# A change to a kernel

A Trainium2 kernel in Tile. Each change is traced through the code before it is run; then its result is given, and at the end why.

## The inputs

From the reference program:

~~~python
D_MODEL = 1024
BATCH = 1
SEQ = 1024
DEPTH = 1
HEAD_DIM = 64
NA_HEADS = 8
NB_HEADS = 8
NB_KV_HEADS = 2
GRID_W = 64
NA_KH_MAX = 8
NA_KW = 16
WIN = 128
BLOCK = 128
ROPE_THETA = 10000.0
D_FF = 2816
EPS = 1e-6
WIDTH_A = NA_HEADS * HEAD_DIM
WIDTH_BQ = NB_HEADS * HEAD_DIM
WIDTH_BKV = NB_KV_HEADS * HEAD_DIM
D_IN = 3 * WIDTH_A + WIDTH_BQ + 2 * WIDTH_BKV + 2 * D_MODEL
SPLITS = (WIDTH_A, 2 * WIDTH_A, 3 * WIDTH_A,
          3 * WIDTH_A + WIDTH_BQ,
          3 * WIDTH_A + WIDTH_BQ + WIDTH_BKV,
          3 * WIDTH_A + WIDTH_BQ + 2 * WIDTH_BKV,
          3 * WIDTH_A + WIDTH_BQ + 2 * WIDTH_BKV + D_MODEL)
kernel_name = "hybrid_natten_swa_gated_macaron"
_drawn_inputs = setup_inputs
def setup_inputs(seed: int = 0) -> dict:
    key = jax.random.key(seed)
    ks = jax.random.split(key, 20)
    f32 = jnp.float32
    def w(k, shape, fan_in):
        return jax.random.normal(k, shape, f32) * (fan_in ** -0.5)
    def gain(k, shape):
        return 1.0 + 0.02 * jax.random.normal(k, shape, f32)
    return {
        "x": jax.random.normal(ks[0], (BATCH, SEQ, D_MODEL), f32),
        "ffn1_norm": gain(ks[1], (DEPTH, D_MODEL)),
        "ffn1_w_gate": w(ks[2], (DEPTH, D_MODEL, D_FF), D_MODEL),
        "ffn1_w_up": w(ks[3], (DEPTH, D_MODEL, D_FF), D_MODEL),
        "ffn1_w_down": w(ks[4], (DEPTH, D_FF, D_MODEL), D_FF),
        "mix_norm": gain(ks[5], (DEPTH, D_MODEL)),
        "w_in": w(ks[6], (DEPTH, D_MODEL, D_IN), D_MODEL),
        "na_rpb": 0.1 * jax.random.normal(ks[7], (DEPTH, NA_HEADS, 2 * NA_KH_MAX - 1, 2 * NA_KW - 1), f32),
        "sink_logit": 0.5 * jax.random.normal(ks[8], (DEPTH, NB_HEADS), f32),
        "w_branch_a": w(ks[9], (DEPTH, WIDTH_A, D_MODEL), WIDTH_A),
        "w_branch_b": w(ks[10], (DEPTH, WIDTH_BQ, D_MODEL), WIDTH_BQ),
        "w_out": w(ks[11], (DEPTH, D_MODEL, D_MODEL), D_MODEL),
        "ffn2_norm": gain(ks[12], (DEPTH, D_MODEL)),
        "ffn2_w_gate": w(ks[13], (DEPTH, D_MODEL, D_FF), D_MODEL),
        "ffn2_w_up": w(ks[14], (DEPTH, D_MODEL, D_FF), D_MODEL),
        "ffn2_w_down": w(ks[15], (DEPTH, D_FF, D_MODEL), D_FF),
        "final_norm": gain(ks[16], (D_MODEL,)),
    }
def setup_inputs(seed=0):
    import zlib
    import numpy as np
    out = dict(_drawn_inputs(seed))
    spreads = {}
    factors = {'ffn1_norm': 6.131,
     'mix_norm': 8.0,
     'na_rpb': 7.705,
     'sink_logit': 8.0,
     'ffn2_norm': 7.302,
     'final_norm': 2.86}
    for name, (base, spread) in spreads.items():
        noise = np.random.default_rng([zlib.crc32(name.encode()), seed]).standard_normal(out[name].shape)
        drawn = base * np.exp(spread * noise) if base else spread * noise
        out[name] = __import__('jax').numpy.asarray(drawn.astype(out[name].dtype))
    for name, factor in factors.items():
        out[name] = (out[name] * factor).astype(out[name].dtype)
    return out
~~~

## The kernel

This version passes the check below. Parts that the changes do not touch are left out, as marked.

~~~python
from contextlib import ExitStack
import numpy as np
import concourse.bass as bass
import concourse.tile as tile
from concourse import mybir
from concourse.masks import make_identity
from concourse._compat import with_exitstack
F32 = mybir.dt.float32
F32R = mybir.dt.float32r
AF = mybir.ActivationFunctionType
ALU = mybir.AluOpType
P = 128
T = 1024
D = 1024
NC8 = D // P
NTT = T // P
FF = 2816
NF = FF // P
HD = 64
GW = 64
ROWS = T // GW
NEG = -1.0e30
BIG = 1.0e38
EPS = 1e-6
QA, KA, VA, QB, KVB, GA, GB = 0, 512, 1024, 1536, 2048, 2304, 3328
def f32v(ap):
    return ap.bitcast(F32)
@with_exitstack
def trunk_kernel(ctx, tc, x, xt, n1, wg1, wu1, wd1, nm, win, rpb, sink, wa, wb, wo,
# ... lines 30 to 33 left out
    const = ctx.enter_context(tc.tile_pool(name="const", bufs=1))
    main = ctx.enter_context(tc.tile_pool(name="main", bufs=1))
    ps = ctx.enter_context(tc.tile_pool(name="ps", bufs=4, space=bass.MemoryType.PSUM))
    dram = ctx.enter_context(tc.tile_pool(name="dram", bufs=1, space=bass.MemoryType.DRAM))
    uid = [0]
    def nm_(s):
        uid[0] += 1
        return f"{s}_{uid[0]}"
    ident = const.tile([P, P], F32, name="ident")
    make_identity(nc, ident)
    nhalf4 = const.tile([P, 4], F32, name="nhalf")
    nc.gpsimd.memset(nhalf4, -0.5)
    nhalf = nhalf4[:, 0:1]
    ar = {}
    fa = main.tile([P, 4096], F32, name="fa")
    fx = {}
    def new_fx(k, dt=F32):
        fx[k] = main.tile([P, 1024], dt, tag=f"fx{k}", bufs=1, name=nm_("fx"))
        return fx[k]
    def new_ar(g, dt=F32R):
        ar[g] = main.tile([P, 4, 1024], dt, tag=f"ar{g}", bufs=1, name=nm_("ar"))
        return ar[g]
    def slot(k):
        return ar[k // 4][:, k % 4, :]
    def bank(tag):
        return ps.tile([P, 512], F32, tag=tag, name=nm_(tag))
    def raw4():
        return main.tile([P, 1024], F32, tag="raw", bufs=4, name=nm_("raw"))
    def xs4():
        return main.tile([P, 1024], F32, tag="xs", bufs=2, name=nm_("xs"))
    def ws4():
        return main.tile([P, 1024], F32R, tag="ws", bufs=8, name=nm_("ws"))
    def split(dst_hi, dst_lo, src, eng=None):
        nc.scalar.copy(dst_hi, src)
        (eng or nc.vector).tensor_tensor(dst_lo, src, f32v(dst_hi), op=ALU.subtract)
    def load_split(h, l, src_ap, a, b, r=None, eng=None):
        n = a * b
        r = raw4() if r is None else r
        nc.sync.dma_start(r[:, :n].rearrange("p (a b) -> p a b", a=a), src_ap)
        split(h[:, :n], l[:, :n], r[:, :n], eng)
        return (h[:, :n].rearrange("p (a b) -> p a b", a=a), l[:, :n].rearrange("p (a b) -> p a b", a=a))
    def w_cols(w, c0, n=P):
        return w[:, c0:c0 + n].rearrange("(c p) f -> p c f", p=P)
    def load_w(w, c0, r=None, eng=None):
        return load_split(ws4(), ws4(), w_cols(w, c0), w.shape[0] // P, P, r, eng)
    def load_gain(g):
        gb = const.tile([P, 1152], F32, tag="gain", bufs=1, name=nm_("gain"))
        nc.sync.dma_start(gb[:, :D], g.partition_broadcast(P))
        return gb[:, :D]
    def normed(h, gb, xs=None, parts=1):
        xs = xs4() if xs is None else xs
        w = D // parts
        cols = [slice(i * w, (i + 1) * w) for i in range(parts)]
        st = const.tile([P, 4], F32, tag="st", bufs=4, name=nm_("st"))
        for i, c in enumerate(cols):
            nc.scalar.activation(xs[:, c], h[:, c], AF.Square, scale=D ** -0.5, accum_out=st[:, i:i + 1])
        if parts == 2:
            nc.gpsimd.tensor_tensor(st[:, 0:1], st[:, 0:1], st[:, 1:2], op=ALU.add)
        nc.gpsimd.tensor_scalar(st[:, 0:1], st[:, 0:1], EPS, None, op0=ALU.add)
        nc.gpsimd.tensor_tensor(st[:, 2:3], st[:, 0:1], nhalf, op=ALU.pow)
        for c in cols:
            nc.vector.scalar_tensor_tensor(out=xs[:, c], in0=h[:, c], scalar=st[:, 2:3], in1=gb[:, c],
                                           op0=ALU.mult, op1=ALU.mult)
        return xs
    def turned(xs):
        pts = []
        for half in range(2):
            pt = bank("d")
            for c in range(4):
                nc.tensor.transpose(pt[:, c * P:(c + 1) * P], xs[:, (half * 4 + c) * P:(half * 4 + c + 1) * P], ident)
            pts.append(pt.rearrange("p (c t) -> p c t", c=4))
        return pts
    def mm3(banks, first, last, lhs, rhs, **kw):
        for b, r in zip(banks, rhs):
            nc.tensor.matmul(b, lhs[0], r[0], start=first, stop=False, **kw)
        for b, r in zip(banks, rhs):
            nc.tensor.matmul(b, lhs[0], r[1], start=False, stop=False, **kw)
        for b, r in zip(banks, rhs):
            nc.tensor.matmul(b, lhs[1], r[0], start=False, stop=last, **kw)
    def drain(gen, n=1 << 30):
        for _ in range(n):
            if next(gen, gen) is gen:
                return
    def res(t):
        return fx[t] if t < 4 else fa[:, (t - 4) * 1024:(t - 3) * 1024]
    def transition(pre, gain, turn_tile, post, halves=1, ahead=2):
        h, xs = {}, {}
        n = NTT // halves
        for base in range(0, NTT, n):
            for t in (base, base + 1):
                h[t] = pre(t)
            xs[base] = normed(h.pop(base), gain)
            yield
            for t in range(base, base + n):
                for k in range(t + 2, t + 1 + ahead) if base and t == base else (t + (ahead if base else 2),):
                    if k < base + n:
                        h[k] = pre(k)
                if t + 1 < base + n:
                    xs[t + 1] = normed(h.pop(t + 1), gain)
                turn_tile(t, xs.pop(t))
                if t:
                    post(t - 1)
                yield
        post(NTT - 1)
    B11, B21, T2, T1, B22, T3, T4 = range(7)
    def rhs(o):
        return [ar[o][:, k:k + 2, :].rearrange("p a (b t) -> p (a b) t", b=2) for k in (0, 2)]
    kept = []
    def to_strassen(t, xs):
        pa, pb = turned(xs)
        tt = t % 4
        cols = slice(tt * P, (tt + 1) * P)
        def put(o, src, eng=None):
            h, l = rhs(o)
            split(h[:, :, cols], l[:, :, cols], src, eng)
        x11 = res(tt)[:, :512].rearrange("p (c t) -> p c t", c=4)
        x21 = res(tt)[:, 512:].rearrange("p (c t) -> p c t", c=4)
        if t < 4:
            put(B11, pa)
            put(B21, pb)
            nc.scalar.copy(x11, pa)
            nc.scalar.copy(x21, pb)
            return
        t1 = res(t)[:, :512].rearrange("p (c t) -> p c t", c=4)
        t2 = res(t)[:, 512:].rearrange("p (c t) -> p c t", c=4)
        nc.vector.tensor_tensor(t1, pa, x11, op=ALU.subtract)
        put(T1, t1)
        nc.vector.tensor_tensor(t2, pb, t1, op=ALU.subtract)
        put(T2, t2)
        put(B22, pb)
        nc.vector.tensor_tensor(x11, t2, x11, op=ALU.subtract)
        nc.vector.tensor_tensor(x21, x21, t2, op=ALU.subtract)
        if kept:
            x12 = main.tile([P, 512], F32, tag="s1", bufs=1, name=nm_("s1"))
            nc.scalar.copy(x12.rearrange("p (c t) -> p c t", c=4), pa)
            nc.sync.dma_start(kept[0][t - 4], x12)
    def strassen_rest():
        for o, k in ((T3, 0), (T4, 512)):
            h, l = rhs(o)
            for tt in range(4):
                cols = slice(tt * P, (tt + 1) * P)
                split(h[:, :, cols], l[:, :, cols], res(tt)[:, k:k + 512].rearrange("p (c t) -> p c t", c=4))
    NP = NF // 2
    PRODUCTS = ("P1", "P2", "P5", "P6", "P7", "P3", "P4")
    RIGHT = dict(P1=B11, P2=B21, P6=T2, P5=T1, P7=T3, P3=B22, P4=T4)
    def products(src, n, after, at_end, extra, ring, by_hand=False, order=PRODUCTS):
        seq = [(i, p, m) for i in range(n) for p in order for m in range(2)]
        early = [(i, p, m) for i in (range(2, 5) if by_hand else range(3)) for p in ("P1", "P2") for m in range(2)]
        if by_hand:
            early = [(i, p, m) for p in ("P2", "P1") for i in range(2) for m in range(2)] + early
        shared = (2, 3, 4) if by_hand else (2,)
        seq = early + [s for s in seq if s not in early]
        raws, ahead, lhs, snap, bks = {}, {}, {}, [{} for _ in range(n)], [{} for _ in range(n)]
        nraw, nsn = [0], [0]
        def raw_slot():
            r = nraw[0] % (4 + len(extra))
            nraw[0] += 1
            return res(extra[r - 4]) if r >= 4 else raw4()
        def sn(kept=False):
            if kept:
                return main.tile([P, 512], F32, tag="hs", bufs=6, name=nm_("hs"))
            k = ring[nsn[0] % len(ring)]
            nsn[0] += 1
            return res(k // 2)[:, k % 2 * 512:k % 2 * 512 + 512]
        def load(i, m, half, k=None):
            if k is not None:
                nraw[0] = k
            r = raws[i, m, half] = raw_slot()
            fetch(r, i, m, half)
        def load_ahead(i):
            for m in range(2):
                ahead[i, m] = main.tile([P, 1024], F32, tag="ws", bufs=8, name=nm_("ahead"))
                fetch(ahead[i, m], i, m, 0)
        def load_early(i, m, r, part):
            if i:
                ahead[i, m] = r
                fetch(r, i, m, 0)
            else:
                if (0, m, 0) not in raws:
                    raws[0, m, 0] = raw_slot()
                fetch(raws[0, m, 0], i, m, 0, slice(4 * part, 4 * part + 4))
        def fetch(r, i, m, half, part=slice(0, NC8)):
            nc.sync.dma_start(r.rearrange("p (c f) -> p c f", f=P)[:, part], src(i, m, half)[:, part])
        def pieces(q):
            i, p, m = seq[q]
            if i and (i, p, m) in early:
                a = ahead[i, m][:, 512 if p == "P2" else 0:][:, :512]
                todo = {}
            else:
                for half in range(1 if by_hand and (i, p, m) in early else 2):
                    if (i, m, half) not in raws:
                        load(i, m, half)
                r1, r2 = raws[i, m, 0], raws.get((i, m, 1))
                a11, a12, a21, a22 = [None if r is None else r[:, k:k + 512] for r in (r1, r2) for k in (0, 512)]
                a = dict(P1=a11, P2=a12, P6=a11, P7=a21, P3=a12, P4=a22).get(p)
                if p == "P5":
                    a = main.tile([P, 512], F32, tag="s1", bufs=1, name=nm_("s1"))
                todo = dict(P5=dict(a=(a, a21, a22, ALU.add), b=(a21, a11, a21, ALU.subtract), c=(a11, a, a11, ALU.subtract)),
                            P3=dict(a=(a12, a12, a11, ALU.subtract))).get(p, {})
            w = []
            def hi():
                w.append(ws4())
                nc.scalar.copy(w[0][:, :512], a)
            def lo():
                nc.vector.tensor_tensor(w[0][:, 512:], a, f32v(w[0][:, :512]), op=ALU.subtract)
                lhs[q] = w[0]
            def op(d, x, y, o):
                nc.vector.tensor_tensor(d, x, y, op=o)
            return {k: (lambda t=todo[k]: op(*t)) if k in todo else dict(hi=hi, lo=lo)[k]
                    for k in ("a", "hi", "lo", "b", "c") if k in todo or len(k) == 2}
        def prep(q):
            if q < len(seq):
                for f in pieces(q).values():
                    f()
        def multiply(q):
            i, p, m = seq[q]
            w = lhs.pop(q)
            h, l = rhs(RIGHT[p])
            first = p in ("P1", "P2", "P5")
            if p in ("P1", "P6", "P7", "P4"):
                if i in shared and p == "P6":
                    first = True
                if first:
                    bks[i]["W", m] = bank("d" if i in shared and p == "P1" else "g")
                b = bks[i]["W", m]
            elif p == "P2":
                if i in shared:
                    bks[i]["X", m] = bks[i]["W", m]
                    first = False
                else:
                    bks[i]["X", m] = bank("d" if i or by_hand else "g")
                b = bks[i]["X", m]
            else:
                if p == "P5":
                    bks[i]["Y", m] = bank("d")
                b = bks[i]["Y", m]
# ... lines 270 to 275 left out
        def prep_until(n):
            while done[0] < min(n, len(seq)):
                prep(done[0])
                done[0] += 1
        begun, ended, half_done = [0], [0], {}
        def finish(q):
            if q not in half_done:
                half_done[q] = after(*seq[q], bks[seq[q][0]], snap[seq[q][0]], sn)
            return half_done[q] or iter(())
        def run():
            while begun[0] < len(seq):
                q = begun[0]
                begun[0] += 1
                prep_until(q + (1 if q < 4 else 2 if q < len(early) else 6 if by_hand and seq[q][0] <= 4 else 8))
                yield from multiply(q)
                while ended[0] < begun[0]:
                    drain(finish(ended[0]))
                    at_end(len(seq) - 1 - ended[0])
                    ended[0] += 1
        def hand_over(n):
            done[0] = begun[0] = n
            nraw[0] = 7
        return load, prep_until, run(), load_ahead, lambda *k: pieces(seq.index(k)), \
            (lambda *k: multiply(seq.index(k)), lambda *k: finish(seq.index(k))), hand_over, load_early
    def behind(prods):
        run, load_ahead = prods[2:4]
        def post(t):
            if t >= 3:
                drain(run, 10)
            if t in (3, 4):
                load_ahead(t - 2)
        return post
    def hidden(wg, wu, at_end, ring=(8, 9, 10, 11), by_hand=False):
        shared = (2, 3, 4) if by_hand else (2,)
        rooms = {}
        def room(i, key, m, sn):
            if not by_hand or i < 2 or (i, key) == (2, "P1"):
                return sn(True)
            if (i, key) not in rooms:
                rooms[i, key] = f32v(ws4()) if i == 4 else xs4() if key == "11" else \
                    const.tile([P, 1152], F32, tag="gain", bufs=1, name=nm_("kept"))
            return rooms[i, key][:, m * 512:m * 512 + 512]
        def put(i, p, src):
            nc.gpsimd.dma_start(hid[PRODUCTS.index(p), i], src)
        def after(i, p, m, bks, snap, sn):
            p1 = snap.get(("P1", m))
            if by_hand and i < 2 and p == "P2":
                c = snap["11", m] = room(i, "11", m, sn)
                nc.vector.tensor_tensor(c, bks["X", m], rms["row"], op=ALU.mult)
            elif by_hand and i < 2 and p == "P1":
                c = snap["11", m]
# ... lines 327 to 391 left out
    def pair_slots(s):
        return slot(s), slot(s + 1)
    def load_pair(dst, src, eng=None):
        r = raw4()
        nc.sync.dma_start(r, src)
        split(dst[0], dst[1], r, eng)
    SOURCE = dict(P1="B11", P2="B21", P5="B11", P6="B11", P3="B22", P7="B12", P4="B21")
    class Down:
        ORDER = ("P2", "P1", "P5", "P6", "P3", "P7", "P4")
        def __init__(self, n, w, scale, place, left=None, dram=None, loads={}, ring=(22, 24, 26), shift=0):
            self.n, self.w, self.scale, self.place, self.left, self.dram, self.loads = n, w, scale, place, left, dram, loads
            self.seq = [(k, p) for k in self.ORDER for p in range(n)]
            self.dk = [k for k in self.ORDER if k in dram]
            self.nd = (n + 1) // 2
            self.raw, self.nraw, self.done, self.ent, self.tiles, self.loaded = {}, 0, 0, {}, {}, {}
            self.TAIL = min(n, 5)
            self.ring, self.shift, self.RING = ring, shift, 4 + len(ring)
            self.W = self.Y = None
        def blocks(self, name, p, n=1):
            g, k = self.place[name][p]
            while n > 1 and self.place[name][p + n - 1] != (g, k + n - 1):
                n -= 1
            if g not in self.tiles:
                t = xs4() if isinstance(g, str) else new_ar(g, F32).rearrange("p a f -> p (a f)")
                self.tiles[g] = t.rearrange("p (c f) -> p c f", f=512)
            return self.tiles[g][:, k:k + n, :]
        def load_blocks(self, name, n=None):
            p = self.loaded.get(name, 0)
            n = self.n if n is None else min(self.n, p + n)
            while p < n:
                dst = self.blocks(name, p, min(2, n - p))
                r0 = p + (self.n if name[1] == "2" else 0)
                c0 = 512 if name[2] == "2" else 0
                k = dst.shape[1]
                nc.sync.dma_start(dst, self.w[r0 * P:(r0 + k) * P, c0:c0 + 512].rearrange("(c p) f -> p c f", p=P))
                p += k
            self.loaded[name] = n
        def load_left(self, upto):
            while self.nraw <= min(upto, len(self.dk) * self.nd - 1):
                k, a = divmod(self.nraw, self.nd)
                n = min(2, self.n - 2 * a)
                r = self.raw[self.nraw] = raw4()[:, :n * 512].rearrange("p (c f) -> p c f", f=512)
                nc.sync.dma_start(r, self.dram[self.dk[k]][2 * a:2 * a + n].rearrange("c p f -> p c f"))
                self.nraw += 1
# ... lines 436 to 457 left out
        def prep_until(self, n):
            while self.done < min(n, len(self.seq)):
                self.prep(self.done)
                self.done += 1
        def at_end(self, n):
            if n == 10:
                self.load_blocks("B11")
            elif n == 7:
                self.load_left(2)
            elif n == 6:
                self.load_blocks("B21")
            elif n in (4, 2, 0):
                self.prep_until(4 - n // 2)
        def multiply(self, e, j):
            k, p = self.seq[e]
            s, t = self.ent[e]
            b = (self.W if k in ("P1", "P6", "P7", "P4") else self.Y)[j]
            js = slice(j * P, (j + 1) * P)
            mm3([b], p == 0 and k in ("P1", "P2", "P5"), p == self.n - 1, (s[:, js], s[:, 512:][:, js]),
                [(t[:, :512], t[:, 512:])], skip_group_check=True)
        def evict(self, k, j):
            w = k in ("P1", "P6", "P7", "P4")
            t = j + (4 if k in ("P5", "P7", "P4") else 0)
            n = 1 if k in ("P5", "P6", "P7", "P3") else 0
            sl = res(t)[:, n * 512:(n + 1) * 512]
            nc.vector.scalar_tensor_tensor(out=sl, in0=(self.W if w else self.Y)[j], scalar=self.scale, in1=sl,
                                           op0=ALU.mult, op1=ALU.add)
# ... lines 485 to 501 left out
        def tail(self, j):
            for e in range(len(self.seq) - self.TAIL, len(self.seq)):
                self.multiply(e, j)
            self.evict("P4", j)
        def into(self, tr, prods):
            last, done = len(self.seq) - self.RING, 0
            first = min(5 * self.n, last - 1) if self.n > self.RING else last - 1
            for e in self.run():
                for g in {first: (0, 1), last: (2, 3, 4, 6)}.get(e, ()) if self.n > self.RING else {last: range(7)}.get(e, ()):
                    if ar[g].dtype != F32R:
                        new_ar(g)
                if done < 5 and e >= first:
                    next(tr)
                    done += 1
                if e >= last:
                    prods[1](min(8, 2 * (e - last + 1)))
            drain(tr)
    def down_ffn(wd, src):
        place = {n: [divmod(h0 + p, 8) for p in range(NP)] for n, h0 in (("B11", 0), ("B22", NP), ("B21", NP + 7), ("B12", 2 * NP + 7))}
        place["B22"][7:] = [(f"xs{k // 2}", k % 2) for k in range(4)]
        loads = {}
        for t in range(NTT):
            loads.setdefault(2 + t, []).append(lambda d, t=t: nc.sync.dma_start(res(t), src(t)))
        for name, e0 in (("B12", 8), ("B22", 19)):
            for a in range((NP + 1) // 2):
                loads.setdefault(e0 + a, []).append(lambda d, name=name: d.load_blocks(name, 2))
        return Down(NP, wd, 0.5, place, dram={k: hid[i] for i, k in enumerate(PRODUCTS)}, loads=loads)
    hid = dram.tile([len(PRODUCTS), NP, P, 512], F32, name="hid")
# ... lines 530 to 535 left out
    e_d = dram.tile([8, 8, 31, 24], F32, name="e_d")
    bias_d = dram.tile([8, P, 384], F32, name="bias_d")
# ... lines 538 to 544 left out
    def behind_ffn1(n):
        down.at_end(n)
        if n <= 60 and spread:
            nc.sync.dma_start(*spread.pop(0))
    hg = hidden(wg1, wu1, behind_ffn1, (8, 10, 9, 11), by_hand=True)
    LOADS = """
# ... lines 551 to 553 left out
    TABLE = """
# ... lines 555 to 578 left out
        mm:P6.0.1 a:P3.0.0 x:P6.0.0 hi:P4.0.0 lo:T3.3 mm:P6.0.1 hi:P3.0.0 a:P3.0.1 mm:P6.0.1 lo:T4.0 hi:P3.0.1
        mm:P7.0.0 t:4.3 load:1.0.1 x:P6.0.1 mm:P7.0.0 hi:P4.0.1 lo:P3.0.1 mm:P7.0.0 hi:T4.3 t:4.2 load:1.0.0 mm:P7.0.0
        lo:T4.3 hi:T4.2 mm:P7.0.1 lo:P3.0.0 load:1.1.0 mm:P7.0.1 lo:T4.2 mm:P7.0.1 lo:P4.0.1 mm:P7.0.1 x:P7.0.0
        mm:P3.0.0 lo:T4.1 x:P7.0.0 mm:P3.0.0 x:P7.0.1 mm:P3.0.0 x:P1.0.1 mm:P3.0.0 x:P2.4.1 mm:P3.0.1 lo:P4.0.0
        mm:P3.0.1 x:P7.0.1 x:P1.1.1 mm:P3.0.1 mm:P3.0.1 x:P1.1.0 mm:P4.0.0 x:P1.1.0 mm:P4.0.0 x:P1.1.1 mm:P4.0.0
        mm:P4.0.0 mm:P4.0.1 mm:P4.0.1 mm:P4.0.1 mm:P4.0.1
    """
    def keep_busy(n):
        b = bank("g")
        for i in range(n):
            k = i % 4 * P
            nc.tensor.transpose(b[:, k:k + P], ident, ident)
    def first_stage():
        load, _, _, _, pieces, (multiply, finish), hand_over, load_early = hg
        n1c = const.tile([P, NC8], F32, name="n1c")
        ones = const.tile([P, 1], F32, name="ones")
        nc.gpsimd.memset(ones, 1.0)
        nc.scalar.dma_start(n1c, n1)
        nc.scalar.activation(ones, ones, AF.Silu)
        nc.gpsimd.memset(ones, 1.0)
        toks, early = new_ar(4, F32), [new_ar(g, F32) for g in (5, 6)]
        for token in LOADS.split():
# ... lines 601 to 603 left out
            if op == "x":
                cols = slice(512 * a[1], 512 * a[1] + 512) if len(a) > 1 else slice(0, 1024)
                nc.sync.dma_start(res(t)[:, cols], xt[t][:, cols])
            elif op == "k":
                nc.sync.dma_start(toks[:, t - 4], x2[t])
            elif op == "h":
                load(0, t, 1, 2 + t)
            else:
                k = 2 * (t - 1) + a[1]
                load_early(t, a[1], early[k // 4][:, k % 4] if t else None, a[-1])
        room = [xs4(), xs4()]
        sq = [room[k // 2][:, k % 2 * 512:k % 2 * 512 + 512] for k in range(4)]
        place = (0, 1, 2, 3, 1, 2, 3, 1)
        sums = {1: (0, 1), 2: (0, 2), 3: (0, 3), 4: (0, 1), 5: (0, 2), 6: (3, 1)}
        st = [[const.tile([P, 4], F32, tag="st", bufs=4, name=nm_("st")) for _ in range(2)] for _ in range(2)]
        mean, r, pc, mm = [], [None, None], {}, {}
        def block(c, h, n):
            k = n if h else c % 2
            return res(4 + c if h else 2 * n + c // 2)[:, k * 512:k * 512 + 512]
        RIGHTS = dict(B11=B11, B21=B21, B22=B22, T1=T1, T2=T2, T3=T3, T4=T4)
        BLOCKS = dict(B11=(0, 0), B21=(0, 1), B22=(1, 1), T1=(1, 0), T2=(1, 1), T3=(0, 0), T4=(0, 1))
        def do(op, a):
            if op == "square":
                n, c = int(a[0]), int(a[1])
                nc.scalar.activation(sq[place[4 * (1 - n) + c]], block(c, 0, n), AF.Square, scale=D ** -0.5)
            elif op == "add":
                d, e = [sq[k] for k in sums[int(a[0])]]
                nc.vector.tensor_tensor(d, d, e, op=ALU.add)
            elif op == "sum":
                i = int(a[0])
                if i == 0:
                    mean.append(bank("g"))
                for k in range(4):
                    nc.tensor.matmul(mean[0][:, k:k + 1], sq[3 * i][:, k * P:(k + 1) * P], ones, start=i + k == 0, stop=i == 1,
                                     skip_group_check=True)
            elif op == "eps":
                i = int(a[0])
                nc.vector.tensor_scalar(st[i][1], st[1][0] if i else mean[0][:, :4], EPS, None, op0=ALU.add)
            elif op == "pow":
                i = int(a[0])
                nc.gpsimd.tensor_tensor(st[i][0], st[i][1], nhalf4, op=ALU.pow)
            elif op == "spread":
                i = int(a[0])
                r[i] = bank("d" if i else "g")
                for k in range(4):
                    nc.tensor.transpose(r[i][:, k * P:(k + 1) * P], st[i][0][:, k:k + 1].to_broadcast([P, P]), ident)
            elif op == "stat":
                t = int(a[0])
                nc.scalar.activation(toks[:, t - 4], toks[:, t - 4], AF.Square, scale=D ** -0.5,
                                     accum_out=st[1][0][:, t - 4:t - 3])
            elif op == "keep":
                rms["row"] = main.tile([P, 512], F32, tag="s1", bufs=1, name=nm_("s1"))
                nc.scalar.copy(rms["row"], r[0])
            elif a[0] == "X":
                c = int(a[1])
                h, l = [v[:, c, :] for v in rhs(B21)]
                if op == "hi":
                    nc.scalar.activation(h, block(c, 0, 1), AF.Copy, scale=n1c[:, 4 + c:5 + c])
                else:
                    nc.vector.scalar_tensor_tensor(out=l, in0=block(c, 0, 1), scalar=n1c[:, 4 + c:5 + c], in1=f32v(h),
                                                   op0=ALU.mult, op1=ALU.subtract)
            elif op == "y":
                n, h, c = int(a[0][0]) - 1, int(a[0][1]) - 1, int(a[1])
                d, k = block(c, h, n), 4 * n + c
                nc.vector.scalar_tensor_tensor(out=d, in0=d, scalar=n1c[:, k:k + 1],
                                               in1=rms["row"] if (n, h) == (1, 0) else r[h], op0=ALU.mult, op1=ALU.mult)
            elif op == "t":
                c = int(a[1])
                y11, y21, y12, y22 = block(c, 0, 0), block(c, 0, 1), block(c, 1, 0), block(c, 1, 1)
                d, u, v = {"1": (y12, y12, y11), "2": (y22, y22, y12), "3": (y11, y22, y11), "4": (y21, y21, y22)}[a[0]]
                nc.vector.tensor_tensor(d, u, v, op=ALU.subtract)
            elif a[0] in RIGHTS:
                c = int(a[1])
                src, g = block(c, *BLOCKS[a[0]]), RIGHTS[a[0]]
                if ar[g].dtype != F32R:
                    new_ar(g)
                h, l = [v[:, c, :] for v in rhs(RIGHTS[a[0]])]
                if op == "hi":
                    nc.scalar.copy(h, src)
                else:
                    nc.vector.tensor_tensor(l, src, f32v(h), op=ALU.subtract)
            elif op == "load":
                i, m, half = [int(k) for k in a]
                load(i, m, half, {(0, 0): 4, (0, 1): 5, (1, 0): 6}[m, half])
            else:
                q = int(a[1]), a[0], int(a[2])
                if op == "mm":
                    if q not in mm:
                        mm[q] = multiply(*q)
                    drain(mm[q], 1)
                elif op == "x":
                    drain(finish(*q), 1)
                else:
                    if q not in pc:
                        pc[q] = pieces(*q)
                    pc[q].pop(op)()
        keep_busy(28)
        for token in TABLE.split():
            op, a = token.split(":")
            do(op, a.split("."))
        hand_over(30)
    E = mybir.EngineType
    with tc.manual_schedule(engines={E.DVE, E.Activation, E.PE, E.SP, E.Pool}):
        first_stage()
    tc.no_sync_barrier()
    drain(hg[2])
    h_d = dram.tile([T, D], F32, name="h_d")
    z_d = dram.tile([GA, T], F32, name="z_d")
    zr_d = dram.tile([5, P, T], F32, name="zr_d")
    zs_d = [dram.tile([NC8 * P, T], F32R, name=f"zs_d{k}") for k in range(2)]
    g_d = dram.tile([2 * D, T], F32, name="g_d")
    u_d = dram.tile([4, P, 512], F32, name="u_d")
    y_d = dram.tile([D, T], F32, name="y_d")
    kept.append(u_d)
    gain = load_gain(nm[0])
    mix = {}
    groups = [[(12, 13), (14, 15)], [(16, 17), (0, 1)], [(4, 5), (8, 9)], [(2, 3), (6, 7)], [(10, 11), (18, 19)]]
    NG = len(groups)
    gates = [dc for dc in [*range(8, 16), *range(8)] if 18 + dc not in sum((p for g in groups for p in g), ())]
    def store_z(i, p, m, bks, snap, sn):
        a, b = groups[i][m]
        def put(ch, n, c):
            cols = slice(n * 512, (n + 1) * 512)
            if ch < 8:
                h, l = [main.tile([P, 512], F32R, tag="hs", bufs=6, name=nm_("hs")) for _ in range(2)]
                split(h, l, c)
                for d, t in zip(zs_d, (h, l)):
                    nc.gpsimd.dma_start(d[ch * P:(ch + 1) * P, cols], t)
            elif ch < 18:
                nc.gpsimd.dma_start(z_d[ch * P:(ch + 1) * P, cols], c)
            else:
                nc.gpsimd.dma_start(g_d[(ch - 18) * P:(ch - 17) * P, cols], c)
        key, src, ch, n = dict(P1=("11", "W", a, 0), P2=("11", "X", a, 0), P5=("22", "Y", b, 1), P6=("21", "W", a, 1),
                               P7=("22", "W", b, 1), P3=("21", "Y", a, 1), P4=("12", "W", b, 0))[p]
        scale = 0.125 if ch in (0, 1, 2, 3, 12, 13, 14, 15) else 1.0
        bk = bks[src, m]
        if p == "P1" and i == 2:
            snap["P1", m] = sn(True)
            nc.scalar.copy(snap["P1", m], bk)
            return
        add = None
        if p in ("P2", "P7", "P3") and not (p == "P2" and i == 2):
            c = add = snap[key, m]
        else:
            c = snap[key, m] = sn()
            if p != "P2":
                add = snap.get(("P1", m))
        if add is None:
            nc.scalar.mul(c, bk, scale)
        else:
            nc.vector.scalar_tensor_tensor(out=c, in0=bk, scalar=scale, in1=add, op0=ALU.mult, op1=ALU.add)
        if p in ("P2", "P7", "P3", "P4"):
            put(ch, n, c)
    def down1(t):
        if t >= 4:
            down.tail(t - 4)
        nc.sync.dma_start(h_d[t * P:(t + 1) * P, :], res(t))
        return res(t)
    def rope(k):
        r0 = (12 + k) * P
        if "rope" not in mix:
            mix["rope"] = [new_fx(i) for i in range(2)]
            for i in range(2):
                nc.sync.dma_start(mix["rope"][i], c_rope[i])
        x, y = xs4(), xs4()
        nc.sync.dma_start(x, z_d[r0:r0 + P, :])
        for q in range(4):
            o = r0 + 32 * (q ^ 1)
            nc.sync.dma_start(y[32 * q:32 * q + 32, :], z_d[o:o + 32, :])
        nc.vector.tensor_tensor(x, x, mix["rope"][0], op=ALU.mult)
        nc.vector.tensor_tensor(y, y, mix["rope"][1], op=ALU.mult)
        nc.vector.tensor_tensor(x, x, y, op=ALU.add)
        nc.gpsimd.dma_start(zr_d[k], x)
    def by_block(a):
        return a.rearrange("p (b j x) -> p j b x", b=NTT, x=16)
    def in_block(a):
        return a.rearrange("p (j b x) -> p j b x", b=NTT, x=16)
    def v_b():
        mix["vb"] = [new_fx(k, F32R).rearrange("p (t d) -> p t d", t=NTT) for k in (0, 1)]
        mix["vr"] = xs4()
        nc.sync.dma_start(mix["vr"], z_d[17 * P:18 * P, :])
    def order_v():
        r = xs4()
        nc.scalar.copy(in_block(r), by_block(mix["vr"]))
        mix["vr"] = r
    def turn_v():
        r = mix["vr"]
        for n in range(2):
            pt = bank("g")
            for i in range(4):
                nc.tensor.transpose(pt[:, i * P:(i + 1) * P], r[:, (4 * n + i) * P:(4 * n + i + 1) * P], ident)
            pt = pt.rearrange("p (b s d) -> p b s d", s=2, d=HD)
            for s in range(2):
                v = mix["vb"][s][:, 4 * n:4 * n + 4, :]
                split(v[:, :, :HD], v[:, :, HD:], pt[:, :, s, :])
    def halves(a):
        return a[:HD], a[HD:]
    def hi_q(src, dst, k):
        nc.scalar.copy(halves(dst)[k], halves(src)[k])
    def lo_q(src, dst, k, eng=nc.vector):
        eng.tensor_tensor(halves(dst)[1 - k], halves(src)[k], f32v(halves(dst)[k]), op=ALU.subtract)
    def load_twice(src):
        r = raw4()
        for a in halves(r):
            nc.sync.dma_start(a, src)
        return r
    def kd_b():
        return [slot(8), slot(9)]
    def kl_b():
        return [slot(10), slot(11)]
    def qs_b(t):
        return slot((12, 13, 14, 15, 20, 21, 22, 23)[t]).rearrange("p (h k) -> p h k", h=8)
    def keep_u():
        h, l = rhs(T4)
        for i in range(2):
            r = raw4()
            nc.sync.dma_start(r.rearrange("p (t f) -> p t f", t=2), u_d[2 * i:2 * i + 2].rearrange("t p f -> p t f"))
            cols = slice(i * 256, i * 256 + 256)
            v = [a[:, :, cols].rearrange("p c (t x) -> p c t x", t=2) for a in (h, l)]
            split(v[0], v[1], r.rearrange("p (t c x) -> p c t x", t=2, c=4))
    def k_b():
        for k in range(2):
            r = load_twice(zr_d[4, k * HD:(k + 1) * HD, :])
            split(in_block(kd_b()[k]), in_block(kl_b()[k]), by_block(r))
    def q_b(n):
        if n == 0:
            mix["q"] = [raw4() for _ in range(4)]
            for c in range(4):
                nc.sync.dma_start(mix["q"][c], zr_d[c])
        for c in range(4):
            src = by_block(mix["q"][c])[:, 4 * n:4 * n + 4]
            for k in range(2):
                dst = ar[3 + 2 * n][:, :, (4 * k + c) * P:(4 * k + c + 1) * P].rearrange("p t (b x) -> p t b x", x=16)
                hi_q(src, dst, k)
                lo_q(src, dst, k)
    def gate_first():
        mix["gate"] = load_w(win[0], GA + gates[0] * P, xs4())
    hooks = {}
    def at_end(n):
        for f, *a in hooks.get(n, ()):
            f(*a)
    def hook(n, *f):
        hooks.setdefault(n, []).append(f)
    for c in range(4):
        hook(14 * (NG - 1) - 8 - 3 * c, rope, c)
    hook(14 * (NG - 2) - 6, rope, 4)
    hook(14 * (NG - 2) - 12, v_b)
    hook(14 * (NG - 2) - 24, order_v)
    hook(14 * (NG - 3) - 12, turn_v)
    hook(7, q_b, 0)
    hook(6, k_b)
    hook(4, q_b, 1)
    hook(2, gate_first)
    hook(1, keep_u)
    pg = products(lambda i, m, half: w_cols(win[0], groups[i][m][half] * P), NG, store_z, at_end, (2, 3), range(8, 16),
                  order=("P1", "P2", "P5", "P6", "P7", "P4", "P3"))
    down.into(transition(down1, gain, to_strassen, behind(pg), 2), pg)
    kept.clear()
    strassen_rest()
    masks = const.tile([P, 1152], F32, tag="gain", bufs=1, name=nm_("masks"))
    mask_a = masks[:, :768].rearrange("p (s k) -> p s k", s=2)
    mask_b = masks[:, 768:]
    nc.sync.dma_start(mask_a, c_mask_a.rearrange("s p k -> p s k"))
    nc.sync.dma_start(mask_b, c_mask_b)
    sk = main.tile([P, 8], F32, name="sk")
    nc.sync.dma_start(sk, sink[0].partition_broadcast(P))
    nsk = main.tile([P, 8], F32, name="nsk")
    nc.vector.tensor_scalar_mul(nsk, sk, -1.0)
    drain(pg[2])
    mix["lo"] = main.tile([P, 512], F32, tag="s1", bufs=1, name=nm_("s1")).rearrange("p (k s t) -> p k s t", k=2, s=2)
    heads_a = {}
    def bias_slot(s):
        return fa[:, 768 * s:768 * s + 768].rearrange("p (e k) -> p e k", e=2)
    def load_bias(s, h):
        braw = raw4()[:, :384]
        nc.sync.dma_start(braw, bias_d[h])
        for e in range(2):
            nc.vector.tensor_tensor(bias_slot(s)[:, e, :].rearrange("p (d r w) -> p d r w", d=3, r=ROWS),
                                    braw.rearrange("p (r d w) -> p d r w", d=3, w=8),
                                    mask_a[:, e, :].rearrange("p (d r w) -> p d r w", d=3, r=ROWS), op=ALU.add)
    def prep_a(hp):
        slots = [slot(k) for k in ((12, 13, 14, 15, 20, 21) if hp % 2 == 0 else (22, 23, 8, 9, 10, 11))]
        qs, kd, kl = slots[0:2], slots[2:4], slots[4:6]
        def head(k, base, lo):
            r0 = (base + hp) * P + k * HD
            return zs_d[lo][r0:r0 + HD, :]
        for k in range(2):
            for lo, dst in enumerate((kd, kl)):
                for a in halves(dst[k]):
                    nc.gpsimd.dma_start(a, head(k, 4, lo))
            for lo in range(2):
                nc.gpsimd.dma_start(halves(qs[k])[k ^ lo], head(k, 0, lo))
            yield
        r = raw4()
        nc.sync.dma_start(r, z_d[(8 + hp) * P:(9 + hp) * P, :])
        yield
        yield
        yield
        va = [new_fx(k, F32R).rearrange("p (b d) -> p b d", d=P) for k in ((2, 3) if hp % 2 == 0 else (0, 1))]
        heads_a[hp] = (qs, kd, kl, va)
        for n in range(2):
# ... lines 905 to 912 left out
    def u_half(c, n):
        h, l = rhs(((B11, T4), (B21, B22))[c // 4][n])
        return h[:, c % 4, :], l[:, c % 4, :]
    def gate(dc, steps):
        w = mix.pop("gate")
        bs = [bank("g"), bank("g")]
        for k, c in enumerate((4, 5, 6, 7, 0, 1, 2, 3)):
            mm3(bs, k == 0, k == NC8 - 1, (w[0][:, c, :], w[1][:, c, :]), [u_half(c, n) for n in range(2)])
            yield
            if k in steps:
                steps[k]()
        gt = xs4()
        for n in range(2):
            nc.scalar.copy(gt[:, n * 512:(n + 1) * 512], bs[n])
        nc.gpsimd.dma_start(g_d[dc * P:(dc + 1) * P, :], gt)
    def fetch_branch(r, w, dc):
        nc.sync.dma_start(r.rearrange("p (c f) -> p c f", f=P), w_cols(w, dc * P))
        return r
    def branch_w(w, dc, eng=None, r=None):
        t = ws4()
        if r is None:
            r = fetch_branch(raw4()[:, :512], w, dc)
        split(t[:, :512], t[:, 512:], r, eng)
        return [t[:, k:k + 512].rearrange("p (c f) -> p c f", f=P) for k in (0, 512)]
    Y_A, Y_B = ((12, 13), (14, 15), (20, 21), (22, 23)), ((4, 5), (6, 7), (0, 1), (2, 3))
    def branch_mm(bs, w, y):
        for c in range(4):
            mm3(bs, c == 0, c == 3, (w[0][:, c, :], w[1][:, c, :]),
                [[slot(k)[:, n * 512:(n + 1) * 512] for k in y[c]] for n in range(2)])
            yield
    def fetch_y(r0):
        mix["y", r0] = raw4()
        nc.sync.dma_start(mix["y", r0], y_d[r0:r0 + P, :])
    def split_y(slots, r0, eng):
        h, l = [slot(k) for k in slots]
        r = mix.pop(("y", r0))
        if r0 < 512:
            r = in_block(r)
            h, l = by_block(h), by_block(l)
        split(h, l, r, eng)
    a_order = [dc for p in range(4) for dc in (p, p + 4)]
    a_mm, a_raw = [], {}
    def branch_a(i):
        w = branch_w(wa[0], a_order[i], nc.gpsimd, a_raw.get(i))
        bs = [bank("gd"[i % 2]) for _ in range(2)]
        a_mm.append((bs, branch_mm(bs, w, Y_A)))
    def merged(dc):
        return slot((16, 17, 18, 19, 24, 25, 26, 27)[dc])
    def gate_b(dc):
        rb = xs4()
        nc.sync.dma_start(rb, g_d[D + dc * P:D + (dc + 1) * P, :])
        nc.scalar.activation(rb, rb, AF.Sigmoid)
        return rb
    def branch_b():
        for c in range(2, 4):
            split_y(Y_B[c], c * P, nc.vector if c == 2 else nc.gpsimd)
        for g in (4, 6):
            new_ar(g, F32)
        nxt = branch_w(wb[0], 0, nc.vector), gate_b(0)
        for dc in range(NC8):
# ... lines 973 to 977 left out
            for n in range(2):
                sl = slice(n * 512, (n + 1) * 512)
                nc.vector.tensor_tensor(merged(dc)[:, sl], bs[n], rb[:, sl], op=ALU.mult)
    def filler():
        for dc, nxt in zip(gates, gates[1:] + [None]):
            if nxt is not None:
                yield from gate(dc, {4: lambda: mix.update(gate=load_w(win[0], GA + nxt * P))})
            else:
                yield from gate(dc, {0: lambda: [fetch_y(c * P) for c in range(2)],
                                     4: lambda: [split_y(Y_B[c], c * P, nc.gpsimd) for c in range(2)],
                                     5: lambda: [fetch_y(c * P) for c in range(2, 4)]})
        yield from branch_b()
        for i in range(2):
# ... lines 991 to 996 left out
    def small(name, n=2):
        return main.tile([P, 2], F32, tag=name, bufs=n, name=nm_(name))
    ybox = {}
    def units_b():
        for j in range(NTT):
            for c in range(4):
                def write(o, j=j, c=c):
                    if c == 0:
                        ybox["b"] = xs4()[:, :512].rearrange("p (c t) -> p c t", c=4)
                    lo = mix["lo"][:HD, c % 2]
                    nc.scalar.copy(lo, o[HD:])
                    for s in range(2):
                        nc.vector.tensor_tensor(ybox["b"][s * HD:s * HD + HD, c, :], o[:HD, s, :], lo[:, s, :], op=ALU.add)
                    if c == 3:
                        nc.gpsimd.dma_start(y_d[:512, j * P:(j + 1) * P].rearrange("(c p) t -> p c t", p=P), ybox["b"])
# ... lines 1012 to 1021 left out
                def write(o, j=j, hp=hp):
                    y = fa[:, 3072:4096]
                    lo = mix["lo"][:HD, j % 2]
                    nc.scalar.copy(lo, o[HD:, :, 0, :])
                    nc.vector.tensor_tensor(lo, o[:HD, :, 1, :], lo, op=ALU.add)
                    for s in range(2):
                        rows = slice(s * HD, s * HD + HD)
                        nc.vector.tensor_tensor(y[rows, j * P:(j + 1) * P], o[:HD, s, 0, :], lo[:, s, :], op=ALU.add)
                    if j in (3, 7) and hp < 3:
                        cols = slice((j - 3) * P, (j + 1) * P)
                        nc.gpsimd.dma_start(y_d[512 + hp * P:512 + (hp + 1) * P, cols], y[:, cols])
# ... lines 1033 to 1061 left out
    def turn(un):
        nk = un["nk"]
        un["p"] = [ws4()[:, :768].rearrange("p (k s t) -> p k s t", k=3, s=2) for _ in range(2)]
        for s in range(2):
            pt = bank("d")
            for i in range(nk):
                nc.tensor.transpose(pt[:, i * P:(i + 1) * P], un["pr"][s][:, i * P:(i + 1) * P], ident)
            if len(un["v"]) == 2:
                dst = [un["p"][s][:, :nk, k, :] for k in range(2)]
            else:
                dst = [un["p"][k][:, :nk, s, :] for k in range(2)]
            split(dst[0], dst[1], pt[:, :nk * P].rearrange("p (k t) -> p k t", k=nk))
    def values(un):
        b = bank("g")
        last = un["nk"] - 1
# ... lines 1077 to 1090 left out
    def filling(share):
        nonlocal spent
        spent += rate * share
        drain(fill, int(spent))
        spent -= int(spent)
    def all_units():
        yield from units_b()
        yield from units_a()
# ... lines 1099 to 1133 left out
    def load_h(t):
        nc.sync.dma_start(res(t), h_d[t * P:(t + 1) * P, :])
    left_d = dram.tile([4, 4, P, 512], F32, name="left_d")
    def quarter(k, p):
        m = merged(p + (4 if k in ("P2", "P4") else 0))
        return m[:, :512] if k in ("P1", "P2") else m[:, 512:]
# ... lines 1140 to 1145 left out
    def a_prep(dc):
        r = raw4()
        nc.sync.dma_start(r, g_d[dc * P:(dc + 1) * P, :])
        nc.scalar.activation(r, r, AF.Sigmoid)
        return r
    def combine(p):
        a11, a12, a22 = [quarter(k, p) for k in ("P1", "P2", "P4")]
        a21 = merged(p)[:, 512:]
        s = [res(4 + 2 * (p % 2) + k // 2)[:, k % 2 * 512:k % 2 * 512 + 512] for k in range(4)]
        for i, (a, b, op) in enumerate(((a21, a22, ALU.add), (s[0], a11, ALU.subtract), (a12, s[1], ALU.subtract),
                                        (a11, a21, ALU.subtract))):
            nc.vector.tensor_tensor(s[i], a, b, op=op)
            nc.gpsimd.dma_start(left_d[i, p], s[i])
# ... lines 1159 to 1179 left out
    merge = down
    down = down_ffn(wd2[0], lambda t: h_d[t * P:(t + 1) * P, :])
    hg = hidden(wg2, wu2, down.at_end)
    def down2(t):
        if t >= 4:
            merge.tail(t - 4)
        nc.sync.dma_start(h_d[t * P:(t + 1) * P, :], res(t))
        return res(t)
# ... lines 1188 to 1191 left out
    def finish(t):
        y = normed(res(t), gain, raw4() if t in (5, 7) else None, 2)
        for n in range(2):
            sl = slice(n * 512, (n + 1) * 512)
            nc.sync.dma_start(out2[t][:, sl], y[:, sl])
    LO, HI = slice(0, 512), slice(512, 1024)
    late = {}
    def square(t, c, k):
        y, st = late[t]
        nc.scalar.activation(y[:, c], res(t)[:, c], AF.Square, scale=D ** -0.5, accum_out=st[:, k:k + 1])
    def begin(t):
        y, st = late[t] = raw4() if t in (5, 7) else xs4(), const.tile([P, 4], F32, tag="st", bufs=4, name=nm_("st"))
        square(t, HI, 1)
        nc.gpsimd.tensor_scalar(st[:, 1:2], st[:, 1:2], EPS, None, op0=ALU.add)
        nc.vector.tensor_tensor(y[:, HI], res(t)[:, HI], gain[:, HI], op=ALU.mult)
    def rest(t):
        square(t, LO, 0)
        st = late[t][1]
        nc.gpsimd.tensor_tensor(st[:, 0:1], st[:, 0:1], st[:, 1:2], op=ALU.add)
        nc.gpsimd.tensor_tensor(st[:, 2:3], st[:, 0:1], nhalf, op=ALU.pow)
    def scale(t):
        y, st = late[t]
        nc.vector.scalar_tensor_tensor(out=y[:, LO], in0=res(t)[:, LO], scalar=st[:, 2:3], in1=gain[:, LO],
                                       op0=ALU.mult, op1=ALU.mult)
        nc.sync.dma_start(out2[t][:, LO], y[:, LO])
        nc.scalar.activation(y[:, HI], y[:, HI], AF.Copy, scale=st[:, 2:3])
        nc.scalar.dma_start(out2[t][:, HI], y[:, HI])
# ... lines 1219 to 1229 left out
def _consts():
    half = HD // 2
# ... lines 1232 to 1235 left out
    rope = np.stack([np.tile(cos.T, (4, 1)), np.tile(np.concatenate([-sin.T, sin.T]), (2, 1))]).astype(np.float32)
# ... lines 1237 to 1257 left out
_INS = ['x', 'xt', 'ffn1_norm', 'ffn1_w_gate', 'ffn1_w_up', 'ffn1_w_down', 'mix_norm', 'w_in', 'na_rpb', 'sink_logit',
        'w_branch_a', 'w_branch_b', 'w_out', 'ffn2_norm', 'ffn2_w_gate', 'ffn2_w_up', 'ffn2_w_down', 'final_norm']
_OUTS = [((1, 1024, 1024), 'float32')]
def kernel(**inputs):
# ... lines 1262 to 1265 left out
    order = np.arange(T).reshape(ROWS, NTT, 8).transpose(1, 0, 2).reshape(-1)
# ... lines 1267 to 1276 left out
    for name, v in data.items():
        a = np.ascontiguousarray(v)
        arrays[f"in_{name}_dram"] = a
        args.append(nc.dram_tensor(f"in_{name}_dram", a.shape, mybir.dt.from_np(a.dtype), kind="ExternalInput").ap())
    for i, (shape, dtype) in enumerate(_OUTS):
        dt = mybir.dt.from_np(np.dtype(dtype))
        args.append(nc.dram_tensor(f"out_{i}_dram", shape, dt, kind="ExternalOutput").ap())
# ... lines 1284 to 1290 left out
~~~

## The check

Each version is built for the chip and then run in the instruction-level simulator with its race detector on. The run must end, and the outputs must be finite and agree with the reference within bounds. A version can fail by a data race, a semaphore race, a deadlock, NaN or inf, wrong values, a read of memory that it has not written, or a refusal by the build. The simulator fills memory that was never written with NaN and refuses most reads of bytes that still belong to an earlier tile. Tile gives a tile its slot at its first write; tiles of one tag take their slots in the order in which the code first writes them, while other ready work may be reordered; a deadlock over slots is found when the kernel is built.

## Change 1, to the kernel above

~~~diff
--- before.py
+++ after.py
@@ -176,8 +176,8 @@
     NP = NF // 2
     PRODUCTS = ("P1", "P2", "P5", "P6", "P7", "P3", "P4")
     RIGHT = dict(P1=B11, P2=B21, P6=T2, P5=T1, P7=T3, P3=B22, P4=T4)
-    def products(src, n, after, at_end, extra, ring, by_hand=False, order=PRODUCTS):
-        seq = [(i, p, m) for i in range(n) for p in order for m in range(2)]
+    def products(src, n, after, at_end, extra, ring, by_hand=False):
+        seq = [(i, p, m) for i in range(n) for p in PRODUCTS for m in range(2)]
         early = [(i, p, m) for i in (range(2, 5) if by_hand else range(3)) for p in ("P1", "P2") for m in range(2)]
         if by_hand:
             early = [(i, p, m) for p in ("P2", "P1") for i in range(2) for m in range(2)] + early
@@ -720,6 +720,10 @@
     groups = [[(12, 13), (14, 15)], [(16, 17), (0, 1)], [(4, 5), (8, 9)], [(2, 3), (6, 7)], [(10, 11), (18, 19)]]
     NG = len(groups)
     gates = [dc for dc in [*range(8, 16), *range(8)] if 18 + dc not in sum((p for g in groups for p in g), ())]
+    def by_block(a):
+        return a.rearrange("p (b j x) -> p j b x", b=NTT, x=16)
+    def in_block(a):
+        return a.rearrange("p (j b x) -> p j b x", b=NTT, x=16)
     def store_z(i, p, m, bks, snap, sn):
         a, b = groups[i][m]
         def put(ch, n, c):
@@ -729,6 +733,9 @@
                 split(h, l, c)
                 for d, t in zip(zs_d, (h, l)):
                     nc.gpsimd.dma_start(d[ch * P:(ch + 1) * P, cols], t)
+            elif ch == 17:
+                nc.gpsimd.dma_start(in_block(z_d[ch * P:(ch + 1) * P, :])[:, :, 4 * n:4 * n + 4, :],
+                                    c.rearrange("p (j b x) -> p j b x", b=4, x=16))
             elif ch < 18:
                 nc.gpsimd.dma_start(z_d[ch * P:(ch + 1) * P, cols], c)
             else:
@@ -748,10 +755,14 @@
             c = snap[key, m] = sn()
             if p != "P2":
                 add = snap.get(("P1", m))
+        o = c
+        if ch == 17:
+            bk = bk.rearrange("p (b j x) -> p b j x", b=4, x=16)
+            o, add = [a if a is None else a.rearrange("p (j b x) -> p b j x", b=4, x=16) for a in (c, add)]
         if add is None:
-            nc.scalar.mul(c, bk, scale)
+            nc.scalar.mul(o, bk, scale)
         else:
-            nc.vector.scalar_tensor_tensor(out=c, in0=bk, scalar=scale, in1=add, op0=ALU.mult, op1=ALU.add)
+            nc.vector.scalar_tensor_tensor(out=o, in0=bk, scalar=scale, in1=add, op0=ALU.mult, op1=ALU.add)
         if p in ("P2", "P7", "P3", "P4"):
             put(ch, n, c)
     def down1(t):
@@ -774,18 +785,10 @@
         nc.vector.tensor_tensor(y, y, mix["rope"][1], op=ALU.mult)
         nc.vector.tensor_tensor(x, x, y, op=ALU.add)
         nc.gpsimd.dma_start(zr_d[k], x)
-    def by_block(a):
-        return a.rearrange("p (b j x) -> p j b x", b=NTT, x=16)
-    def in_block(a):
-        return a.rearrange("p (j b x) -> p j b x", b=NTT, x=16)
     def v_b():
         mix["vb"] = [new_fx(k, F32R).rearrange("p (t d) -> p t d", t=NTT) for k in (0, 1)]
         mix["vr"] = xs4()
         nc.sync.dma_start(mix["vr"], z_d[17 * P:18 * P, :])
-    def order_v():
-        r = xs4()
-        nc.scalar.copy(in_block(r), by_block(mix["vr"]))
-        mix["vr"] = r
     def turn_v():
         r = mix["vr"]
         for n in range(2):
@@ -848,15 +851,13 @@
         hook(14 * (NG - 1) - 8 - 3 * c, rope, c)
     hook(14 * (NG - 2) - 6, rope, 4)
     hook(14 * (NG - 2) - 12, v_b)
-    hook(14 * (NG - 2) - 24, order_v)
     hook(14 * (NG - 3) - 12, turn_v)
     hook(7, q_b, 0)
     hook(6, k_b)
     hook(4, q_b, 1)
     hook(2, gate_first)
     hook(1, keep_u)
-    pg = products(lambda i, m, half: w_cols(win[0], groups[i][m][half] * P), NG, store_z, at_end, (2, 3), range(8, 16),
-                  order=("P1", "P2", "P5", "P6", "P7", "P4", "P3"))
+    pg = products(lambda i, m, half: w_cols(win[0], groups[i][m][half] * P), NG, store_z, at_end, (2, 3), range(8, 16))
     down.into(transition(down1, gain, to_strassen, behind(pg), 2), pg)
     kept.clear()
     strassen_rest()
~~~

### Trace

**Step 1. The hunks in order.**
- `products` loses its `order` argument; `seq` is built from `PRODUCTS`, which ends P3, P4.
- `by_block` and `in_block` move above `store_z`.
- `put` gains a `ch == 17` branch: a permuted DMA into `z_d` rows 17*128 to 18*128.
- The eviction in `store_z` uses rearranged views `o`, `bk`, `add` for channel 17 (ring slots in `res(4..7)`, PSUM tags "g" and "d").
- The old helper definitions and `order_v` go, the latter with an `xs` tile.
- The `order_v` hook goes.
- The call to `products` for `pg` no longer asks for P4 before P3.

**Step 2. Which products evict channel 17?** `groups[1]` is `[(16, 17), (0, 1)]`, so for i=1, m=0: a=16, b=17. The table in `store_z` gives b to P5 (n=1), P7 (n=1) and P4 (n=0). In P5, `snap` for i=1 has no "P1" key, since only `i == 2` stores one. `add` is therefore None, which `a if a is None` handles, and `nc.scalar.mul(o, bk, scale)` runs. In P7, `c = add = snap["22", 0]`. In P4, `c` is a new slot and `add` is None.

**Step 3. Is the permutation consistent?** The bank view has 512 = 4*8*16, shape [128, 4, 8, 16], steps 128, 16, 1. The view of `c` has the same shape with steps 16, 64, 1. Token (b, j, x) of the half therefore lands at j*64 + b*16 + x. The DMA writes `in_block(z_d)[:, :, 4n:4n+4, :]`, shape [128, 8, 4, 16], at j*128 + (4n+b)*16 + x. That is what `nc.scalar.copy(in_block(r), by_block(mix["vr"]))` used to produce. P7 reads and writes the slot through the same view and adds elementwise, so the order agrees with P5's.

**Step 4. Are the new operands legal?** The ScalarE write has three free dims, as the old `order_v` copy did. The `scalar_tensor_tensor` of P7 has an output and `in1` with three unmergeable free dims plus an immediate `scale`. The Trainium skill's page on DVE scalar operands says that the layout with three 3-D patterns carries no immediate. Which layout this instruction takes, and how the builder treats it, is not given. This stays a possible refusal, not an established one.

**Step 5. Are the V rows written before their read?** `seq` has 70 entries: 12 early (P1, P2 of groups 0 to 2), then group 0 at 12–21, group 1 at 22–31, group 2 at 32–41, group 3 at 42–55, group 4 at 56–69. Channel 17 finishes with P4 at q=30. The hook `14 * (NG - 2) - 12` is n=30, so q=39, and `v_b` reads there. `turn_v` at n=16 is q=53 and reads `mix["vr"]`, still in its `xs` tile. The writes come first in code, and Tile orders these accesses. With `order_v` gone, one `xs` tile fewer is taken, and `turn_v` still precedes `gate_first` at n=2.

**Step 6. Do the `rope` hooks still follow their writers?** They fire at n=48, 45, 42, 39, so q=21, 24, 27, 30, for channels 12 to 15. Group 0 ends at q=21 with P4, m=1, which is channel 15, read only at q=30. Channel 12's last half is P3 at q=18. `rope(4)` is n=36, q=33, and channel 16's P3 is at q=28. All hold.

**Step 7. Does the in-place left arithmetic allow P3 before P4?** P3 rewrites `a12` as `a12 - a11`; P4 uses `a22`, which nobody rewrites. The W sum is P1, P6, P7, P4 and the Y sum is P5, P3, so exchanging P3 and P4 leaves each bank's own sequence unchanged. Part of `multiply` is left out; the printed part assigns the banks without regard to that exchange.

**Step 8. Do the final hooks still fire after the last use of the right operand they overwrite?** Group 4 is now P1 56–57, P2 58–59, P5 60–61, P6 62–63, P7 64–65, P3 66–67, P4 68–69.
- `hook(7, q_b, 0)`: fires after q=62 and writes `ar[3]`, which is T1. P5 ended at 61. Closed.
- `hook(6, k_b)`: fires after q=63 and writes slots 8 to 11, `ar[2]`, T2. P6 ended at 63. Closed.
- `hook(4, q_b, 1)`: fires after q=65 and writes `ar[5]`, T3. P7 ended at 65. Closed.
- `hook(1, keep_u)`: fires after q=68 and writes `rhs(T4)`, `ar[6]`. `RIGHT` has `P4=T4`, and P4 with m=1 is q=69. Open.

**Step 9. Does `at_end(1)` really come before the multiply of q=69?** `run` does `yield from multiply(q)`, then `while ended[0] < begun[0]`: it drains `finish` and calls `at_end(len(seq) - 1 - ended[0])`. After q=68, `ended[0]` is 68 and the argument is 70-1-68 = 1. `keep_u` is emitted there. Only then does the loop take q=69, whose `multiply` fetches `h, l = rhs(RIGHT[p])`. Preparation ahead covers only `lhs`, the left side, so nothing has copied T4 beforehand.

**Step 10. How much of T4 is overwritten?** `keep_u` loops i=0, 1 with `cols` 0:256 and 256:512, all four c, in both `h` and `l`. The whole operand becomes the B12 block stored in `u_d` by `to_strassen`. There is no `new_ar(6)`, so it is the same tile and not a stale one. The writes and matmuls are tracked, so Tile orders the overwrite after q=68 and the q=69 read after the overwrite: no race, no NaN. Under the old order P4 was 66–67, and the same hook fell one product later than its last use.

**Step 11. What does the wrong operand reach?** Group 4, m=1 is `(18, 19)`. P4 there adds a22 times B12, instead of a22 times T4, into W. It is evicted as key "12" to channel 19, `g_d` rows 128–255, columns 0–511. T4 is made by `strassen_rest` from `res(tt)[:, 512:]`, which `to_strassen` leaves as `x21 - t2`, not B12. `gates` skips channels in `groups`, so these rows are not recomputed; `a_prep(1)` puts them through the sigmoid. A 128 by 512 block of gate A is finite but unrelated to its right values.

**Step 12. Forecast.** The V permutation itself computes correctly. The fault met on every schedule is `keep_u` at n=1 overwriting T4 before q=69 multiplies by it. It yields finite wrong gates for 128 channels over 512 tokens, beyond any rounding bound. The operand rank in step 4 is a secondary risk that would show earlier, at the build, but it is not established. The likeliest outcome is wrong values.

Verdict before the run: it gives wrong values (chance of passing: 4 in 100).

### Result

The version was refused by the build.

~~~text
AssertionError: scalar_tensor_tensor: in1 lowers to [[4096, 128], [16, 4], [64, 8], [1, 16]], which has 3 free dimensions of more than one element; the compiler back end takes at most two besides the partition dimension (contiguous dimensions merge: slice or rearrange the operand so that they do, or issue one scalar_tensor_tensor per outer index) (the compiler back end: "ScalarTensorTensor instruction requires 2D or 3D inputs")
  line 115, in drain: if next(gen, gen) is gen:
  line 292, in run: drain(finish(ended[0]))
  line 283, in finish: half_done[q] = after(*seq[q], bks[seq[q][0]], snap[seq[q][0]], sn)
  line 765, in store_z: nc.vector.scalar_tensor_tensor(out=o, in0=bk, scalar=scale, in1=add, op0=ALU.mult, op1=ALU.add)
~~~

## Trying a fix

Step 4 anticipated this refusal: the build counts in1's `[16, 4]`, `[64, 8]`, `[1, 16]` as three free dimensions, limit two, in P7's addition for channel 17. One instruction per `b` leaves two. Step 8's fault also needs mending: `keep_u` must follow q=69.

~~~diff
--- before.py
+++ after.py
@@ -763,5 +763,6 @@
             nc.scalar.mul(o, bk, scale)
         else:
-            nc.vector.scalar_tensor_tensor(out=o, in0=bk, scalar=scale, in1=add, op0=ALU.mult, op1=ALU.add)
+            for v in [[a[:, k] for a in (o, bk, add)] for k in range(4)] if ch == 17 else [(o, bk, add)]:
+                nc.vector.scalar_tensor_tensor(out=v[0], in0=v[1], scalar=scale, in1=v[2], op0=ALU.mult, op1=ALU.add)
         if p in ("P2", "P7", "P3", "P4"):
             put(ch, n, c)
@@ -857,5 +858,5 @@
     hook(4, q_b, 1)
     hook(2, gate_first)
-    hook(1, keep_u)
+    hook(0, keep_u)
     pg = products(lambda i, m, half: w_cols(win[0], groups[i][m][half] * P), NG, store_z, at_end, (2, 3), range(8, 16))
     down.into(transition(down1, gain, to_strassen, behind(pg), 2), pg)
~~~

Each of the four additions has at most an 8 by 16 free pattern and covers its own 128 tokens in the same order as before. `hook(0, keep_u)` runs after q=69 has multiplied by T4, and before the gates that start after `drain(pg[2])`. No tile is added. The remaining risks are the permuted DMA into `z_d`, not yet seen to build past P7, and left-out lines. A pass is likely. Chance of passing: 86 in 100.

The patched version passed the check.

The run confirms that the patched version builds and agrees with the reference; it was not run on a chip. The patch cures both faults and keeps the change. It gives up one instruction for four in P7 of channel 17, and `keep_u` starting before q=69. "`keep_u` must follow q=69" holds only while P4 closes `seq`; P4 before P3 would do too. The `hook(0, keep_u)` hunk was not tested alone.

## Why change 1 failed

The rule, at most two free dimensions of more than one element besides the partition dimension for `scalar_tensor_tensor`, comes from the message. Two dimensions merge only where the outer step equals the inner step times its count: 64 is not 1*16, and 16 is not 64*8, so none of the three merge. Before the change this call got plain 512-column slices, and `nc.scalar.copy` in `order_v` did the permutation.

The second rule is one of code order: a hook that overwrites a right operand has to be emitted after the last product that reads it. Tile keeps the order that the code gives to conflicting accesses, so it protects the bytes and not the intent. The old `order` argument put P4 at 66 and 67, ahead of `keep_u`. No run showed this fault by itself; it rests on the printed code, and the lines of `multiply` that issue the matmuls are left out.

On a chip. The build refuses this version, so no program exists and nothing reaches a chip.

The trace in hindsight. Step 4 stopped short and step 12 ranked the outcomes wrongly. Step 4 reached the right operand and then left it as "a possible refusal, not an established one". The refusal does not rest on the immediate that step 4 discusses, but on the count of free dimensions. The printed strides alone give the three dimensions; the limit of two for this instruction comes from the message.

Step 4 also likened the ScalarE write to the old `order_v` copy. That is false for the write: the copy's output `in_block(r)` merges to one contiguous run, and only its input `by_block(mix["vr"])` keeps three free dimensions. The build did accept the new ScalarE write: the patched version keeps it in P5's `nc.scalar.mul` and passed. Step 12 ranked the refusal second, although it said itself that a refusal would show earlier, at the build.

Steps 8 and 9 are sound from the printed code, but the failing version never ran, so its wrong values were not seen.

To carry over. When a change hands a permuted view to `scalar_tensor_tensor`, write out its steps and counts, merge what merges, and compare the remaining free dimensions with that instruction's own limit, here two. Acceptance of such a view by a ScalarE instruction does not carry over. When a change reorders products, check every hook counted from the end against the last use of what it overwrites.
